# Three attention layers followed by a routed mixture of 32 experts

A Trainium2 kernel in raw Bass, and a series of changes to it. Each change is traced through the code, then its result is given.

The kernel runs three attention layers over 512 tokens and then a mixture of 32 experts with two results gathered per token. The sync engine streams dense weights through the `ring` slots and then expert weights through these, `bufA` and `bufB`, the tensor engine does matmuls and transposes into eight PSUM banks, and the scalar and vector engines evacuate them. Gpsimd scatters token rows into `xs`, which the scalar engine has zero-filled, loads one block of `SLOTS` rows per item, and at the end gathers results from `ys` into `ring[0]` and `ring[1]`. Items 0 to 31 alternate between two buffer parities; rows beyond an expert's 128 slots go to overflow items, whose number `n_over` is read at run time. Counted semaphores order all engines and DMAs.

## The inputs

The reference program's inputs, by name, type and shape:

~~~text
x: float32 [1, 512, 1024]
c: float32 [1, 1024]
positions: int32 [1, 512]
ada_w0: float32 [1024, 3072]
ada_b0: float32 [3072]
norm_g0: float32 [1024]
w_in0: float32 [1024, 4096]
lam_q1: float32 [64]
lam_k1: float32 [64]
lam_q2: float32 [64]
lam_k2: float32 [64]
subln_g: float32 [128]
w_out0: float32 [1024, 1024]
ada_w1: float32 [1024, 3072]
ada_b1: float32 [3072]
norm_g1: float32 [1024]
w_in1: float32 [1024, 1728]
q_a_norm_g: float32 [384]
w_q_b: float32 [384, 1536]
kv_a_norm_g: float32 [256]
w_kv_b: float32 [256, 2048]
w_out1: float32 [1024, 1024]
final_norm_g: float32 [1024]
c_2: float32 [1, 1024]
w_mod_2: float32 [1, 1024, 6144]
b_mod_2: float32 [1, 6144]
g_norm1_2: float32 [1, 1024]
w_in_2: float32 [1, 1024, 2560]
conv_w_2: float32 [1, 31, 512]
conv_b_2: float32 [1, 512]
conv_ln_g_2: float32 [1, 512]
conv_ln_b_2: float32 [1, 512]
w_out_2: float32 [1, 1024, 1024]
g_norm2_2: float32 [1, 1024]
w_router_group_2: float32 [1, 1024, 4]
b_router_group_2: float32 [1, 4]
w_router_expert_2: float32 [1, 1024, 32]
b_router_expert_2: float32 [1, 32]
w_exp_gate_2: float32 [1, 32, 1024, 512]
w_exp_up_2: float32 [1, 32, 1024, 512]
w_exp_down_2: float32 [1, 32, 512, 1024]
g_final_2: float32 [1024]
~~~

## The kernel

This version passes the check below. Parts that the changes do not touch are left out, as marked.

~~~python
import math
from contextlib import ExitStack
import numpy as np
import concourse.bass as bass
from concourse import mybir
F32 = mybir.dt.float32
I32 = mybir.dt.int32
ALU = mybir.AluOpType
ACT = mybir.ActivationFunctionType
AX = mybir.AxisListType
P = 128
T = 512
TT = T // P
D = 1024
KT = D // P
W = 512
EPS = 1e-6
HEADS = 8
NEG = -1e30
DA_DIM = 64
LAMBDA_INIT = 0.8 - 0.6 * math.exp(-0.3 * 0)
Q_LORA, KV_LORA, NOPE, ROPE, MLA_V = 384, 256, 128, 64, 128
MLA_SCALE = (NOPE + ROPE) ** -0.5
ALIBI_DIM = 64
TAPS = 31
PAD = TAPS - 1
CH = 4
GROUPS, PER_GROUP = 4, 8
EXPERTS = GROUPS * PER_GROUP
FF = 512
FT = FF // P
SLOTS = 128
MORE = T // SLOTS - 1
OVER = 2 * T // SLOTS
ITEMS = EXPERTS + OVER
R1 = dict(ada_b0=0, norm_g0=24, ada_b1=32, norm_g1=56, b_mod=64, g_norm1=112)
R1_ROWS = 120
R2 = dict(g_norm2=0, qa_g=8, kv_g=11, conv_b=13, ln_g=17, ln_b=21, c=25, c_2=33, subln_g=41)
R2_ROWS = 42
R3_ROWS = TAPS * CH
SOURCES = dict(ada_b0="ada_b0", norm_g0="norm_g0", ada_b1="ada_b1", norm_g1="norm_g1", b_mod="b_mod_2",
               g_norm1="g_norm1_2", g_norm2="g_norm2_2", qa_g="q_a_norm_g", kv_g="kv_a_norm_g", conv_b="conv_b_2",
               ln_g="conv_ln_g_2", ln_b="conv_ln_b_2", c="c", c_2="c_2", subln_g="subln_g")
K_IDENT, K_ROT, K_UPPER, K_ONES, K_INV = 0, 128, 256, 384, 512
K_IOTA4, K_IOTA32, K_ITEM = 513, 517, 549
K_COLS = 549 + OVER
TWO_PI = 2 * math.pi
PI_A = 6.28125
PI_B = float(np.float32(np.round((TWO_PI - PI_A) * 2 ** 22) / 2 ** 22))
PI_C = TWO_PI - PI_A - PI_B
ROUNDER = 12582912.0
PI_BELOW = 3.1415925
class Banks:
    def __init__(self, banks, filled, freed):
        self.banks, self.filled, self.freed, self.n = banks, filled, freed, 0
    def claim(self, pe):
        if self.n >= len(self.banks):
            pe.wait_ge(self.freed, self.n - len(self.banks) + 1)
        self.n += 1
        return self.banks[(self.n - 1) % len(self.banks)]
    def take(self, eng):
        self.n += 1
        eng.wait_ge(self.filled, self.n)
        return self.banks[(self.n - 1) % len(self.banks)]
class Steps:
    def __init__(self, eng, sem):
        self.eng, self.sem, self.n = eng, sem, 0
    def __call__(self, ins):
        ins.then_inc(self.sem, 1)
        self.n += 1
        return self.n
    def settle(self, n=None):
        n = self.n if n is None else n
        if n > 0:
            self.eng.wait_ge(self.sem, n)
def dense_stream():
    units = [("ada0", u) for u in range(4)] + [("win0", u) for u in range(8)]
    units += [("ada0", u) for u in (4, 5)] + [("wout0", u) for u in range(2)]
    units += [("ada1", u) for u in range(4)] + [("win1", u) for u in range(4)]
    units += [("wqb", u) for u in range(2)] + [("wkvb", 0)]
    units += [("ada1", u) for u in (4, 5)] + [("wout1", u) for u in range(2)]
    units += [("mod2", u) for u in range(4)] + [("win2", u) for u in (3, 4, 0, 1, 2)]
    units += [("mod2", u) for u in (4, 5)] + [("wout2", u) for u in range(2)]
    units += [("mod2", u) for u in range(6, 12)]
    return units
def fused_kernel(nc, a, out, xs, ys):
    with ExitStack() as ctx:
        def sb(name, shape, dt=F32):
            return ctx.enter_context(nc.sbuf_tensor(name, shape, dt))
        def sem(name):
            return ctx.enter_context(nc.semaphore(name))
        RING = 4
# ... lines 93 to 129 left out
        psum = [ctx.enter_context(nc.psum_tensor(f"bank{i}", [P, W], F32)) for i in range(8)]
# ... lines 131 to 134 left out
        def tok(buf, n=D, lo=0):
            return buf[:, lo:lo + TT * n].rearrange("p (t n) -> p t n", t=TT)
        def feat(buf, blocks=8, lo=0):
            return buf[:, lo:lo + blocks * T].rearrange("p (b n) -> p b n", b=blocks)
# ... lines 139 to 142 left out
        at = [0]
        def route_buf(*shape):
            n = math.prod(shape)
            view = bufE[:, at[0]:at[0] + n]
            at[0] += n
            return view if len(shape) == 1 else view.rearrange("p (a b) -> p a b", a=shape[0])
        NE = EXPERTS
# ... lines 150 to 177 left out
        N_IN = len(in_loads)
# ... lines 179 to 203 left out
        conv_ready, ln_ready, ln_sq = sem("conv_ready"), sem("layernorm_ready"), sem("ln_squares_ready")
        zero_ready, zeros_out = sem("zero_ready"), sem("zeros_stored")
        gexp_in, gexp_out = sem("router_exp_in"), sem("router_exp_out")
        mask_ready, dest_ready = sem("mask_ready"), sem("dest_ready")
        rows_out = sem("rows_scattered")
        e_in = [[sem(f"expert_{n}_loaded{p}") for n in ("gate", "up", "down")] for p in range(2)]
        xg_in = [sem(f"rows_loaded{p}") for p in range(2)]
        xg_read = sem("rows_transposed")
        xgT_ready = sem("rowsT_ready")
        gate_done, up_done, down_done = sem("gate_done"), sem("up_done"), sem("down_done")
        sg_ready, h_ready, y_ready = sem("silu_gate_ready"), sem("h_ready"), sem("y_ready")
        y_out = [sem(f"y_stored{p}") for p in range(2)]
        gath = sem("results_gathered")
        out_done = sem("out_stored")
        xg_scaled = sem("rows_scaled")
        pe_passed, pool_passed = sem("pe_passed_waits"), sem("pool_passed_waits")
        prod_ready = sem("out_ready")
        stream = dense_stream()
        def source(kind, u):
            if kind in ("ada0", "ada1"):
                w = a["ada_w0" if kind == "ada0" else "ada_w1"]
                return w[:, u * W:(u + 1) * W].rearrange("(k p) n -> p k n", p=P)
            if kind == "mod2":
                return a["w_mod_2"][0][:, u * W:(u + 1) * W].rearrange("(k p) n -> p k n", p=P)
            if kind == "win2":
                return a["w_in_2"][0][:, u * W:(u + 1) * W].rearrange("(k p) n -> p k n", p=P)
            if kind == "wout2":
                return a["w_out_2"][0][:, u * W:(u + 1) * W].rearrange("(k p) n -> p k n", p=P)
            if kind == "win1":
                lo = (0, 512, 704, 1216)[u]
                hi = (512, 704, 1216, 1728)[u]
                return a["w_in1"][:, lo:hi].rearrange("(k p) n -> p k n", p=P)
            if kind == "wqb":
                return a["w_q_b"][:, u * 768:(u + 1) * 768].rearrange("(k p) n -> p k n", p=P)
            if kind == "wkvb":
                return a["w_kv_b"].rearrange("(k p) n -> p k n", p=P)
            w = a[{"win0": "w_in0", "wout0": "w_out0", "wout1": "w_out1"}[kind]]
            return w[:, u * W:(u + 1) * W].rearrange("(k p) n -> p k n", p=P)
# ... lines 242 to 248 left out
        def wqb_views(n):
            slot = ring[n % RING]
            return (slot[:, 0:3 * 4 * NOPE].rearrange("p (k h c) -> p k h c", k=3, h=4),
                    slot[:, 3 * 4 * NOPE:3 * 4 * (NOPE + ROPE)].rearrange("p (k h c) -> p k h c", k=3, h=4))
        def unit_arrival(n):
            return 16 * sum(len(unit_parts(m)) for m in range(n % RING, n + 1, RING))
        def unit_view(n):
            kt, cols = source(*stream[n]).shape[1:]
            return ring[n % RING][:, 0:kt * cols].rearrange("p (k n) -> p k n", k=kt)
        e_slot = [[ring[0], ring[1], ring[2]], [ring[3], bufA, bufB]]
        e_up = [[e_slot[p][j][:, :].rearrange("p (k n) -> p k n", k=KT) for j in range(2)] for p in range(2)]
        e_down = [e_slot[p][2][:, :].rearrange("p (k n) -> p k n", k=FT) for p in range(2)]
        xg = [bufD[0:SLOTS, p * D:(p + 1) * D] for p in range(2)]
        y_sb = [bufD[0:SLOTS, (2 + p) * D:(3 + p) * D] for p in range(2)]
        xgT = [hT[:, 2 * p:2 * p + 2, :].rearrange("p b n -> p (b n)").rearrange("p (k s) -> p k s", k=KT) for p in range(2)]
        xg_t = hT[:, 4:6, :].rearrange("p b n -> p (b n)").rearrange("p (k s) -> p k s", k=KT)
        BANK_K = W // SLOTS
        hTe = [mix[:, p, 0:FT * SLOTS].rearrange("p (f s) -> p f s", f=FT) for p in range(2)]
        sg = [probsT[:, p, 0:FT * SLOTS] for p in range(2)]
        wg_d = a["w_exp_gate_2"][0]
        wu_d = a["w_exp_up_2"][0]
        wd_d = a["w_exp_down_2"][0]
        block = ctx.enter_context(nc.Block())
        @block.sync
        def _(sp):
            for n in range(len(stream)):
                if n >= RING:
                    sp.wait_ge(unit_used, n - RING + 1)
                for dst, src in unit_parts(n):
                    sp.dma_start(dst, src).then_inc(w_in[n % RING], 16)
            def load_expert(p, e):
                for j, w in enumerate((wg_d, wu_d, wd_d)):
                    src = w[bass.ds(e, 1), :, :].rearrange("o (k p) n -> p (o k) n", p=P)
                    dst = e_up[p][j] if j < 2 else e_down[p]
                    sp.dma_start(dst, src).then_inc(e_in[p][j], 16)
            n_dense = len(stream)
            for p in range(2):
                for j, w in enumerate((wg_d, wu_d, wd_d)):
                    slot = 3 * p + j
                    if slot < RING:
                        last = max(n for n in range(n_dense) if n % RING == slot)
                        sp.wait_ge(unit_used, last + 1)
                    dst = e_up[p][j] if j < 2 else e_down[p]
                    sp.dma_start(dst, w[p].rearrange("(k p) n -> p k n", p=P)).then_inc(e_in[p][j], 16)
            with sp.Fori(1, EXPERTS // 2) as i:
                for p in range(2):
                    for j, w in enumerate((wg_d, wu_d, wd_d)):
                        sp.wait_ge((gate_done, up_done, down_done)[j], 2 * i + p - 1)
                        src = w[bass.ds(2 * i + p, 1), :, :].rearrange("o (k p) n -> p (o k) n", p=P)
                        dst = e_up[p][j] if j < 2 else e_down[p]
                        sp.dma_start(dst, src).then_inc(e_in[p][j], 16)
            sp.wait_ge(dest_ready, 1)
            n_over = sp.value_load(over_ids[0:1, OVER:OVER + 1], min_val=0, max_val=OVER)
            with sp.If(n_over > 0), sp.Fori(0, n_over) as k:
                sp.wait_ge(down_done, EXPERTS + k)
                e = sp.value_load(over_ids[0:1, bass.ds(k, 1)], min_val=0, max_val=EXPERTS - 1)
                load_expert(0, e)
            for tt in range(TT):
                sp.wait_ge(prod_ready, tt + 1)
                sp.dma_start(out[0][tt * P:(tt + 1) * P, :], bufA[:, tt * D:(tt + 1) * D]).then_inc(out_done, 16)
            sp.wait_ge(out_done, 16 * TT)
        @block.tensor
        def _(pe):
            act_banks = Banks(psum[0:4], act_filled, act_freed)
            tr_banks = Banks(psum[4:6], tr_filled, tr_freed)
            dve_banks = Banks(psum[6:8], dve_filled, dve_freed)
            unit = [0]
            mm = nc.tensor.matmul
            def open_unit(kind):
                n = unit[0]
# ... lines 319 to 322 left out
            def modulate(kind, count, layer):
                bank = dve_banks.claim(pe)
                for u in range(count):
                    w = open_unit(kind)
                    for j in range(4):
                        for k in range(KT):
                            last = mm(bank[:, 4 * u + j:4 * u + j + 1], w[:, k, j * P:(j + 1) * P],
                                      silu_c[:, 8 * layer + k:8 * layer + k + 1], start=(k == 0), stop=(k == KT - 1))
# ... lines 331 to 336 left out
            def transposes(banks, filled, pieces):
                bank = banks.claim(pe)
                for i, piece in enumerate(pieces):
                    last = nc.tensor.transpose(bank[:, i * P:(i + 1) * P], piece, ident)
                last.then_inc(filled, 1)
# ... lines 342 to 362 left out
            def close_unit(filled, banks):
                pe.wait_ge(filled, banks.n)
                pe.sem_inc(unit_used, 1)
            rope_jobs = [0]
            def rotate(src):
                rope_jobs[0] += 1
                bank = dve_banks.claim(pe)
                mm(bank[:, :], rot, src, start=True, stop=True).then_inc(dve_filled, 1)
            def gate_broadcast(n):
                pe.wait_ge(gatecols_ready, n + 1)
# ... lines 373 to 383 left out
            def attention(base, score, width, weights, ready, pv, splits):
                n_steps = TT * HEADS
                tr_base = tr_banks.n
                def scores(i):
                    for c in range(splits):
                        bank = act_banks.claim(pe)
                        score(bank, i // HEADS, i % HEADS, c).then_inc(act_filled, 1)
                def flip(i):
                    pe.wait_ge(ready, base[1] + i + 1)
                    transposes(tr_banks, tr_filled, [weights(i)[:, j * P:(j + 1) * P] for j in range(width(i // HEADS) // P)])
                def output(i):
                    pe.wait_ge(tr_freed, tr_base + i + 1)
                    bank = dve_banks.claim(pe)
                    pv(bank, i // HEADS, i % HEADS, probsT[:, i % 2, :]).then_inc(dve_filled, 1)
                scores(0)
                scores(1)
                for i in range(n_steps):
                    if i + 2 < n_steps:
                        scores(i + 2)
                    flip(i)
                    if i >= 1:
                        output(i - 1)
                output(n_steps - 1)
            pe.wait_ge(s_in, N_IN * 16)
            for rows, n in ((bufD[:, 0:P], R1_ROWS), (bufD[:, P:2 * P], R2_ROWS), (bufD[:, 2 * P:3 * P], R3_ROWS)):
                bank = act_banks.claim(pe)
                nc.tensor.transpose(bank[:, 0:n], rows[0:n, :], ident[0:n, 0:n]).then_inc(act_filled, 1)
            pe.wait_ge(silu_ready, 1)
            modulate("ada0", 4, 0)
# ... lines 413 to 435 left out
            def score0(bank, t, h, c):
                r = slice(DA_DIM * c, DA_DIM * (c + 1))
                return mm(bank[:, :], A8[r, h, t * P:(t + 1) * P], B8[r, h, :], start=True, stop=True)
# ... lines 439 to 493 left out
            def score1(bank, t, h, c):
                mm(bank[:, :], hT[:, h, t * P:(t + 1) * P], A8[:, h, :], start=True, stop=False)
                r = slice(ROPE * (h % 2), ROPE * (h % 2) + ROPE)
                return mm(bank[:, :], E5[r, h // 2, t * P:(t + 1) * P], E5[r, 4, :], start=False, stop=True)
# ... lines 498 to 532 left out
            def score2(bank, t, h, c):
                r = slice(ALIBI_DIM * (h % 2), ALIBI_DIM * (h % 2 + 1))
                n = P * (t + 1)
                return mm(bank[:, 0:n], A8[r, h // 2, t * P:(t + 1) * P], A8[r, 4 + h // 2, 0:n], start=True, stop=True)
# ... lines 537 to 548 left out
            pe.wait_ge(oT_ready, 16 + 8)
            project_out("wout2", hT)
            modulate("mod2", 4, 1)
            norm_transposes(3)
            bank = dve_banks.claim(pe)
            R = GROUPS + EXPERTS
            for t in range(TT):
                for k in range(KT):
                    last = mm(bank[:, t * R:(t + 1) * R], hT[:, k, t * P:(t + 1) * P], w_router[:, k, :],
                              start=(k == 0), stop=(k == KT - 1))
            last.then_inc(dve_filled, 1)
            pe.wait_ge(mask_ready, 1)
            bank = dve_banks.claim(pe)
            for t in range(TT + 1):
# ... lines 563 to 565 left out
                if t < TT:
                    last = mm(o, upper, mask_v[:, t, :], start=(t == 0), stop=True)
            last.then_inc(dve_filled, 1)
            modulate("mod2", 2, 1)
            gate_broadcast(3)
            pe.wait_ge(act_freed, act_banks.n)
            pe.wait_ge(tr_freed, tr_banks.n)
            pe.wait_ge(dve_freed, dve_banks.n)
            def flip_rows(p, loads, n, first=False):
                pe.wait_ge(xg_in[p], loads)
                if not first:
                    pe.wait_ge(xgT_ready, n)
                pe.sem_inc(pe_passed, 1)
                for k in range(KT):
                    col = k % BANK_K * SLOTS
                    last = nc.tensor.transpose(psum[k // BANK_K][:, col:col + SLOTS], xg[p][:, k * P:(k + 1) * P],
                                               ident[0:SLOTS, 0:SLOTS])
                last.then_inc(xg_read, 1)
            def item(p, loads, n, first=False, ahead=None):
                for j, (role, done) in enumerate(((2, gate_done), (3, up_done))):
                    pe.wait_ge(e_in[p][j], loads)
                    if j == 0:
                        pe.wait_ge(xgT_ready, n + 1)
                        if not first:
                            pe.wait_ge(sg_ready, n)
                    elif not first:
                        pe.wait_ge(h_ready, n)
                    for f in range(FT):
                        for k in range(KT):
                            last = mm(psum[role][:, f * SLOTS:(f + 1) * SLOTS], e_up[p][j][:, k, f * P:(f + 1) * P],
                                      xgT[p][:, k, :], start=(k == 0), stop=(k == KT - 1))
                    last.then_inc(done, 1)
                if ahead is not None:
                    ahead()
                pe.wait_ge(e_in[p][2], loads)
                pe.wait_ge(h_ready, n + 1)
                if not first:
                    pe.wait_ge(y_ready, n)
                for half in range(2):
                    for f in range(FT):
                        last = mm(psum[4 + 2 * p + half][0:SLOTS, :], hTe[p][:, f, :],
                                  e_down[p][:, f, half * W:(half + 1) * W], start=(f == 0), stop=(f == FT - 1))
                last.then_inc(down_done, 1)
            flip_rows(0, 16, 0, first=True)
            item(0, 16, 0, first=True, ahead=lambda: flip_rows(1, 16, 1))
            item(1, 16, 1, ahead=lambda: flip_rows(0, 32, 2))
            with pe.Fori(1, EXPERTS // 2 - 1) as i:
                item(0, 16 * i + 16, 2 * i, ahead=lambda: flip_rows(1, 16 * i + 16, 2 * i + 1))
                item(1, 16 * i + 16, 2 * i + 1, ahead=lambda: flip_rows(0, 16 * i + 32, 2 * i + 2))
            half_n = EXPERTS // 2
            item(0, 16 * half_n, EXPERTS - 2, ahead=lambda: flip_rows(1, 16 * half_n, EXPERTS - 1))
            item(1, 16 * half_n, EXPERTS - 1)
            pe.wait_ge(dest_ready, 1)
            n_over = pe.value_load(over_ids[0:1, OVER:OVER + 1], min_val=0, max_val=OVER)
            with pe.If(n_over > 0), pe.Fori(0, n_over) as k:
                flip_rows(0, 16 * half_n + 16 + 16 * k, EXPERTS + k)
                item(0, 16 * half_n + 16 + 16 * k, EXPERTS + k)
        @block.scalar
        def _(act):
            steps = Steps(act, act_step)
            act_banks = Banks(psum[0:4], act_filled, act_freed)
            tr_banks = Banks(psum[4:6], tr_filled, tr_freed)
            fn = nc.scalar.activation
            act.dma_start(x[:, :, :], a["x"][0].rearrange("(t p) d -> p t d", p=P)).then_inc(s_xin, 16)
            for dst, src in in_loads:
                act.dma_start(dst, src).then_inc(s_in, 16)
            act.dma_start(norm_row[:, :], a["final_norm_g"].unsqueeze(0).to_broadcast([P, D])).then_inc(norm_row_in, 16)
            def evac(banks, freed, dst, cols, func=ACT.Copy, **kw):
                bank = banks.take(act)
                return fn(dst, bank[:, 0:cols], func, **kw)
            def squares(n, need_x):
                if need_x is None:
                    act.wait_ge(s_xin, 16)
                else:
                    act.wait_ge(x_ready, need_x)
                for t in range(TT):
                    fn(C_tok[:, t, :], x[:, t, :], ACT.Square, accum_out=ss[:, t:t + 1]).then_inc(squares_ready, 1)
            def norm_evac(n, shift):
                act.wait_ge(aff_ready, n + 1)
                for k in range(0, KT, 2):
                    bank = act_banks.take(act)
                    fn(hT[:, k, :], bank[:, :], ACT.Identity, bias=mods[:, k:k + 1],
                       scale=aff[:, k:k + 1]).then_inc(act_freed, 1)
                act.wait_ge(act_freed, act_banks.n)
                act.sem_inc(hT_act, 4)
            def gate_evac(n):
                for half in range(2):
                    bank = act_banks.take(act)
                    fn(gate_row[:, half * W:(half + 1) * W], bank[:, :], ACT.Copy).then_inc(act_freed, 1)
                act.wait_ge(act_freed, act_banks.n)
                act.sem_inc(gate_ready, 1)
            def attention(base, width, splits, scale, stage):
                n_steps = TT * HEADS
                def exps(i):
                    act.wait_ge(max_ready, base + i + 1)
                    for c in range(splits):
                        bank = act_banks.take(act)
                        w = width(i // HEADS)
                        j = splits * i + c
                        ins = fn(probs[:, stage(i, c), 0:w], bank[:, 0:w], ACT.Exp, bias=negmax[:, j:j + 1],
                                 scale=scale, accum_out=sums[:, j:j + 1])
                        ins.then_inc(act_freed, 1)
                    act.wait_ge(act_freed, act_banks.n)
                    act.sem_inc(exp_ready, 1)
                def copy_T(i):
                    bank = tr_banks.take(act)
                    w = width(i // HEADS)
                    fn(probsT[:, i % 2, 0:w], bank[:, 0:w], ACT.Copy).then_inc(tr_freed, 1)
                exps(0)
                for i in range(n_steps):
                    if i + 1 < n_steps:
                        exps(i + 1)
                    copy_T(i)
            def outputs_T(dst, scales, n):
                for k in range(n):
                    bank = tr_banks.take(act)
                    fn(dst[:, k, :], bank[:, :], ACT.Copy, scale=scales(k)).then_inc(tr_freed, 1)
                act.wait_ge(tr_freed, tr_banks.n)
                act.sem_inc(oT_ready, n)
# ... lines 685 to 696 left out
            for f in range(16):
                bank = act_banks.take(act)
                if f >= 3:
                    act.wait_ge(rope_ready, f - 2)
                fn(probs[:, f % 3, :], bank[:, :], ACT.Copy, scale=0.125 if f < 8 else 1.0).then_inc(act_freed, 1)
                act.wait_ge(act_freed, act_banks.n)
                act.sem_inc(raw_ready, 1)
            for u in range(2):
                for t in range(TT):
                    bank = act_banks.take(act)
                    fn(D_tok[:, t, u * W:(u + 1) * W], bank[:, :], ACT.Silu).then_inc(act_freed, 1)
            act.wait_ge(act_freed, act_banks.n)
            act.sem_inc(z_ready, 1)
            act.wait_ge(zero_ready, 1)
            xs_flat = xs.rearrange("(p m) d -> p (m d)", p=P).rearrange("p (a b) -> p a b", b=P)
            act.dma_start(xs_flat, zero[:, :].unsqueeze(1).to_broadcast([P, xs_flat.shape[1], P])).then_inc(zeros_out, 16)
            ys_flat = ys[EXPERTS * SLOTS:, :].rearrange("(p m) d -> p (m d)", p=P).rearrange("p (a b) -> p a b", b=P)
            act.dma_start(ys_flat, zero[:, :].unsqueeze(1).to_broadcast([P, ys_flat.shape[1], P])).then_inc(zeros_out, 16)
            attention(0, lambda t: T, 2, 1.0, lambda i, c: 2 * (i % 2) + c)
            gate_evac(0)
            steps(fn(tiny[:, 4:5], col2[:, R2["subln_g"]:R2["subln_g"] + 1], ACT.Copy, scale=1.0 - LAMBDA_INIT))
            steps.settle()
            outputs_T(A8, lambda k: tiny[:, 4:5], 8)
            squares(1, 1)
            norm_evac(1, 0)
            latents = tok(bufA, 768)
            for u, (lo, cols) in enumerate(((0, 512), (512, 192))):
# ... lines 724 to 734 left out
            for b in range(6):
                bank = tr_banks.take(act)
                kw = {} if b == 5 else {"scale": col2[:, R2["qa_g"] + b:R2["qa_g"] + b + 1]}
                fn(B8[:, b, :], bank[:, :], ACT.Copy, **kw).then_inc(tr_freed, 1)
            act.wait_ge(tr_freed, tr_banks.n)
            act.sem_inc(nT_ready, 6)
            pair = 0
            for u in range(2):
                for j in range(6):
                    bank = act_banks.take(act)
                    if j < 4:
                        fn(hT[:, 4 * u + j, :], bank[:, :], ACT.Copy).then_inc(act_freed, 1)
                        continue
                    if pair == 3:
                        act.wait_ge(rope_ready, 16 + 2)
                    fn(probs[:, pair % 3, :], bank[:, :], ACT.Copy).then_inc(act_freed, 1)
                    act.wait_ge(act_freed, act_banks.n)
                    act.sem_inc(raw_ready, 1)
# ... lines 753 to 764 left out
            act.wait_ge(norm_row_used, 1)
            act.dma_start(norm_row[:, :], a["g_final_2"].unsqueeze(0).to_broadcast([P, D])).then_inc(norm_row_in, 16)
            norm_evac(2, 0)
            for j in range(CH):
# ... lines 769 to 775 left out
            for u in range(3):
                for j in range(4):
                    bank = act_banks.take(act)
                    dst = A8[:, 4 * u + j, :] if u < 2 else v2[:, j, :]
                    fn(dst, bank[:, :], ACT.Copy, scale=0.125 if u == 0 else 1.0).then_inc(act_freed, 1)
            act.wait_ge(act_freed, act_banks.n)
            act.sem_inc(qk_ready, 12)
            for j in range(CH):
                bank = tr_banks.take(act)
                fn(hT[:, 4 + j, :], bank[:, :], ACT.Silu, bias=col2[:, R2["ln_b"] + j:R2["ln_b"] + j + 1],
                   scale=col2[:, R2["ln_g"] + j:R2["ln_g"] + j + 1]).then_inc(tr_freed, 1)
            act.wait_ge(tr_freed, tr_banks.n)
            act.sem_inc(oT_ready, CH)
            attention(64, lambda t: P * (t + 1), 1, 1.0, lambda i, c: i % 2)
            gate_evac(2)
            outputs_T(hT, lambda k: 1.0, 4)
            squares(4, 4)
            norm_evac(3, 0)
            act.wait_ge(gexp_in, 1)
            fn(rt_gexp, rt_gexp, ACT.Exp).then_inc(gexp_out, 1)
            act.wait_ge(gexp_in, 2)
            fn(rt_d, rt_d, ACT.Exp).then_inc(gexp_out, 1)
            gate_evac(3)
            def item(p, n, stores, first=False):
                act.wait_ge(gate_done, n + 1)
                if not first:
                    act.wait_ge(h_ready, n - 1)
                fn(sg[p], psum[2][:, 0:FT * SLOTS], ACT.Silu).then_inc(sg_ready, 1)
                act.wait_ge(down_done, n + 1)
                if not first:
                    act.wait_ge(y_out[p], stores)
                steps(fn(y_sb[p][:, 0:W], psum[4 + 2 * p][0:SLOTS, :], ACT.Copy))
                fn(y_sb[p][:, W:D], psum[5 + 2 * p][0:SLOTS, :], ACT.Copy).then_inc(y_ready, 1)
                act.wait_ge(y_ready, n + 1)
                act.dma_start(ys[bass.ds(n * SLOTS, SLOTS), :], y_sb[p]).then_inc(y_out[p], 16)
            item(0, 0, 0, first=True)
            item(1, 1, 0, first=True)
            with act.Fori(1, EXPERTS // 2) as i:
                item(0, 2 * i, 16 * i)
                item(1, 2 * i + 1, 16 * i)
            act.wait_ge(dest_ready, 1)
            act.wait_ge(zeros_out, 32)
            n_over = act.value_load(over_ids[0:1, OVER:OVER + 1], min_val=0, max_val=OVER)
            with act.If(n_over > 0), act.Fori(0, n_over) as k:
                item(0, EXPERTS + k, 8 * EXPERTS + 16 * k)
            for t in range(TT):
                act.wait_ge(x_ready, 5 + t)
                fn(bufC[:, t * D:(t + 1) * D], x[:, t, :], ACT.Square, accum_out=ss[:, t:t + 1]).then_inc(squares_ready, 1)
        @block.gpsimd
        def _(pool):
            steps = Steps(pool, pool_step)
            gp = nc.gpsimd
            steps(gp.memset(half_neg[:, :], -0.5))
            gp.memset(zero[:, :], 0.0).then_inc(zero_ready, 1)
            def rstd(cols, width):
                s, p0, p1, p2 = ss[:, 0:cols], pw[:, 0, 0:cols], pw[:, 1, 0:cols], pw[:, 2, 0:cols]
# ... lines 832 to 843 left out
            def norm_rstd(width=D, cols=TT, arrivals=TT):
                nonlocal count
                count += arrivals
                pool.wait_ge(squares_ready, count)
                rstd(cols, width)
            norm_rstd()
            for t in range(TT):
                norm_rstd(128, 8, 1)
            norm_rstd()
            norm_rstd(1, 8, 1)
            norm_rstd()
            norm_rstd()
            norm_rstd(W, 4, 1)
            norm_rstd()
            pool.wait_ge(dest_ready, 1)
            pool.wait_ge(zeros_out, 32)
            for t in range(TT):
                for k in range(2):
                    gp.indirect_dma_start(xs[:, :], bass.IndirectOffsetOnAxis(ap=dest[:, k, t:t + 1], axis=0),
                                          C_tok[:, t, :], None).then_inc(rows_out, 16)
            pool.wait_ge(rows_out, 16 * 2 * TT)
            def load_rows(p, n):
                gp.dma_start(xg[p], xs[bass.ds(n * SLOTS, SLOTS), :]).then_inc(xg_in[p], 16)
            load_rows(0, 0)
            load_rows(1, 1)
            with pool.Fori(1, EXPERTS // 2) as i:
                for p in range(2):
                    pool.wait_ge(xg_read, 2 * i + p - 1)
                    load_rows(p, 2 * i + p)
            n_over = pool.value_load(over_ids[0:1, OVER:OVER + 1], min_val=0, max_val=OVER)
            with pool.If(n_over > 0), pool.Fori(0, n_over) as k:
                pool.wait_ge(xg_read, EXPERTS + k)
                load_rows(0, EXPERTS + k)
            pool.wait_ge(y_out[0], 8 * EXPERTS + 16 * n_over)
            pool.wait_ge(y_out[1], 8 * EXPERTS)
            pool.sem_inc(pool_passed, 1)
            for t in range(TT):
                for k in range(2):
                    gp.indirect_dma_start(ring[k][:, t * D:(t + 1) * D], None, ys[:, :],
                                          bass.IndirectOffsetOnAxis(ap=dest[:, k, t:t + 1], axis=0)).then_inc(gath, 16)
            norm_rstd()
        @block.vector
        def _(dve):
            steps = Steps(dve, dve_step)
            dve_banks = Banks(psum[6:8], dve_filled, dve_freed)
            act_banks = Banks(psum[0:4], act_filled, act_freed)
            v = nc.vector
            def chain(ins):
                steps(ins)
                steps.settle()
            rstds = [0]
            def wait_rstd():
                rstds[0] += 1
                dve.wait_ge(rstd_ready, rstds[0])
            def first_of(values, best, n, iota, hits, cands, hot, idx):
                bb = lambda c: c.unsqueeze(2).to_broadcast([P, TT, n])
                ib = iota.unsqueeze(1).to_broadcast([P, TT, n])
                chain(v.tensor_tensor(hits, values, bb(best), ALU.is_ge))
                chain(v.scalar_tensor_tensor(out=cands, in0=hits, scalar=-100.0, in1=ib, op0=ALU.mult, op1=ALU.add))
# ... lines 903 to 905 left out
            def route():
# ... lines 907 to 912 left out
                v.tensor_tensor(logits, bank[:, 0:TT * n].rearrange("p (t n) -> p t n", t=TT),
                                b_router[:, :].unsqueeze(1).to_broadcast([P, TT, n]), ALU.add).then_inc(dve_freed, 1)
                dve.wait_ge(dve_freed, dve_banks.n)
                g_log, e_log = logits[:, :, 0:GROUPS], logits[:, :, GROUPS:]
# ... lines 917 to 998 left out
            def scale_x(n):
                wait_rstd()
                for t in range(TT):
                    v.tensor_scalar(C_tok[:, t, :], x[:, t, :], ss[:, t:t + 1], None, ALU.mult).then_inc(xn_ready, 1)
# ... lines 1003 to 1009 left out
            def norm_evac():
                for k in range(1, KT, 2):
                    bank = dve_banks.take(dve)
                    v.tensor_scalar(hT[:, k, :], bank[:, :], aff[:, k:k + 1], mods[:, k:k + 1],
                                    ALU.mult, ALU.add).then_inc(dve_freed, 1)
                dve.wait_ge(dve_freed, dve_banks.n)
                dve.sem_inc(hT_dve, 4)
# ... lines 1017 to 1045 left out
            def attention(base, splits, maxima, combine, post):
                n_steps = TT * HEADS
                def maxes(i):
                    banks = [act_banks.take(dve) for _ in range(splits)]
                    maxima(i, banks)
                maxes(0)
                for i in range(n_steps):
                    if i + 1 < n_steps:
                        maxes(i + 1)
                    if combine is not None:
                        combine(i)
                    if i >= 2:
                        post(i - 2)
                post(n_steps - 2)
                post(n_steps - 1)
            def skip(n):
                act_banks.n += n
# ... lines 1063 to 1160 left out
            def maxima1(i, banks):
                chain(v.tensor_reduce(negmax[:, i:i + 1], banks[0][:, :], AX.X, ALU.max, negate=True))
                v.tensor_scalar(negmax[:, i:i + 1], negmax[:, i:i + 1], MLA_SCALE, None, ALU.mult).then_inc(max_ready, 1)
# ... lines 1164 to 1173 left out
            def post_with_exp(base, post):
                def run(i):
                    dve.wait_ge(exp_ready, base + i + 1)
                    post(i)
                return run
# ... lines 1179 to 1194 left out
            U = bufC[:, 0:CH * (T + PAD)].rearrange("p (c n) -> p c n", c=CH)
# ... lines 1196 to 1233 left out
            def maxima2(i, banks):
                t, h = i // HEADS, i % HEADS
                n = P * (t + 1)
                chain(v.tensor_tensor(banks[0][:, 0:n], banks[0][:, 0:n], alibi[:, h, T - n:T], ALU.add))
                v.tensor_reduce(negmax[:, i:i + 1], banks[0][:, 0:n], AX.X, ALU.max, negate=True).then_inc(max_ready, 1)
            attn2 = tok(bufD, W)
            def post2(i):
# ... lines 1241 to 1254 left out
            norm_evac()
            chain(v.tensor_copy(shift2[:, :], mods[:, 0:8]))
            route()
            gate_columns(3, R1["b_mod"] + 40)
            def flip(p, n, first=False):
                dve.wait_ge(xg_read, n + 1)
                if not first:
                    dve.wait_ge(up_done, n - 1)
                    dve.wait_ge(xgT_ready, n)
                shift_b = shift2[:, :].unsqueeze(2).to_broadcast([P, KT, SLOTS])
                for b in range(2):
                    ks = slice(b * BANK_K, (b + 1) * BANK_K)
                    v.tensor_tensor(xg_t[:, ks, :], psum[b][:, :].rearrange("p (k s) -> p k s", k=BANK_K),
                                    aff[:, ks].unsqueeze(2).to_broadcast([P, BANK_K, SLOTS]), ALU.mult).then_inc(xg_scaled, 1)
                dve.wait_ge(xg_scaled, 2 * n + 2)
                v.tensor_tensor(xgT[p], xg_t, shift_b, ALU.add).then_inc(xgT_ready, 1)
            def swiglu(p, n, first=False):
                dve.wait_ge(sg_ready, n + 1)
                dve.wait_ge(up_done, n + 1)
                if not first:
                    dve.wait_ge(down_done, n - 1)
                v.tensor_tensor(hTe[p], sg[p].rearrange("p (f s) -> p f s", f=FT),
                                psum[3][:, 0:FT * SLOTS].rearrange("p (f s) -> p f s", f=FT), ALU.mult).then_inc(h_ready, 1)
            flip(0, 0, first=True)
            swiglu(0, 0, first=True)
            dve.wait_ge(xgT_ready, 1)
            flip(1, 1, first=True)
            swiglu(1, 1, first=True)
            flip(0, 2)
            with dve.Fori(1, EXPERTS // 2 - 1) as i:
                swiglu(0, 2 * i)
                flip(1, 2 * i + 1)
                swiglu(1, 2 * i + 1)
                flip(0, 2 * i + 2)
            swiglu(0, EXPERTS - 2)
            flip(1, EXPERTS - 1)
            swiglu(1, EXPERTS - 1)
            n_over = dve.value_load(over_ids[0:1, OVER:OVER + 1], min_val=0, max_val=OVER)
            with dve.If(n_over > 0), dve.Fori(0, n_over) as k:
                flip(0, EXPERTS + k)
                swiglu(0, EXPERTS + k)
            dve.wait_ge(gate_ready, 4)
            dve.wait_ge(gath, 16 * 2 * TT)
            for t in range(TT):
                y0, y1 = ring[0][:, t * D:(t + 1) * D], ring[1][:, t * D:(t + 1) * D]
                chain(v.tensor_scalar(y0, y0, wts[:, 0, t:t + 1], None, ALU.mult))
                chain(v.scalar_tensor_tensor(out=y0, in0=y1, scalar=wts[:, 1, t:t + 1], in1=y0, op0=ALU.mult, op1=ALU.add))
                chain(v.tensor_tensor(y0, y0, gate_row[:, :], ALU.mult))
# ... lines 1303 to 1309 left out
def constants():
    k = np.zeros((P, K_COLS), np.float32)
    k[:, K_IDENT:K_IDENT + P] = np.eye(P)
    half = ROPE // 2
    for m in range(P):
        if m % ROPE < half:
            k[m + half, K_ROT + m] = -1.0
        else:
            k[m - half, K_ROT + m] = 1.0
    k[:, K_UPPER:K_UPPER + P] = np.triu(np.ones((P, P)), 1)
    k[:, K_ONES:K_ONES + P] = 1.0
    inv = np.array([10000.0 ** (-i / half) for i in range(half)]).astype(np.float32)
    k[:, K_INV] = np.tile(inv, P // half)
    k[:, K_IOTA4:K_IOTA4 + GROUPS] = np.arange(GROUPS)
    k[:, K_IOTA32:K_IOTA32 + EXPERTS] = np.arange(EXPERTS)
    k[:, K_ITEM:K_ITEM + OVER] = np.arange(OVER)
    return k
def alibi_table():
    q = np.arange(P)[:, None]
    dist = q - (np.arange(T)[None, :] - (T - P))
    windows = np.zeros((P, T))
    for window, dil in ((128, 1), (512, 4), (2048, 16)):
        windows += (dist >= 0) & (dist <= window) & (dist % dil == 0)
    count = np.where(windows > 0, np.log(np.maximum(windows, 1)), NEG)
    slopes = 2.0 ** (-8.0 * np.arange(1, HEADS + 1) / HEADS)
    table = np.where(windows[:, None, :] > 0, -slopes[None, :, None] * dist[:, None, :] + count[:, None, :], NEG)
    return np.ascontiguousarray(table.reshape(P, HEADS * T).astype(np.float32))
_INS = ["x", "c", "positions", "ada_w0", "ada_b0", "norm_g0", "w_in0", "lam_q1", "lam_k1", "lam_q2", "lam_k2", "subln_g",
        "w_out0", "ada_w1", "ada_b1", "norm_g1", "w_in1", "q_a_norm_g", "w_q_b", "kv_a_norm_g", "w_kv_b", "w_out1",
# ... lines 1339 to 1341 left out
def kernel(**inputs):
    import concourse.bacc as bacc
    from concourse.bass_utils import run_bass_kernel_spmd
    nc = bacc.Bacc("TRN2", target_bir_lowering=False, num_devices=1)
# ... lines 1346 to 1349 left out
    for name, value in given.items():
        arrays[f"in_{name}"] = value
        aps[name] = nc.dram_tensor(f"in_{name}", value.shape, mybir.dt.from_np(value.dtype), kind="ExternalInput").ap()
    out = nc.dram_tensor("out_0", (1, T, D), F32, kind="ExternalOutput").ap()
    xs = nc.dram_tensor("expert_rows", (ITEMS * SLOTS, D), F32, kind="Internal").ap()
    ys = nc.dram_tensor("expert_results", (ITEMS * SLOTS, D), F32, kind="Internal").ap()
# ... lines 1356 to 1359 left out
~~~

## The check

Each version is built for the chip and then run in the instruction-level simulator with its race detector on. The run must end, and the outputs must be finite and agree with the reference within bounds. A version can fail by a data race (a PSUM bank conflict among them), a semaphore race, a deadlock, NaN or inf, wrong values, a read of memory that it has not written, or a refusal by the build. The simulator fills memory that was never written with NaN and refuses most reads of bytes that still belong to an earlier tile.

## Change 1, to the kernel above

~~~diff
--- before.py
+++ after.py
@@ -299,7 +299,7 @@
                         sp.dma_start(dst, src).then_inc(e_in[p][j], 16)
             sp.wait_ge(dest_ready, 1)
             n_over = sp.value_load(over_ids[0:1, OVER:OVER + 1], min_val=0, max_val=OVER)
-            with sp.If(n_over > 0), sp.Fori(0, n_over) as k:
+            with sp.Fori(0, n_over) as k:
                 sp.wait_ge(down_done, EXPERTS + k)
                 e = sp.value_load(over_ids[0:1, bass.ds(k, 1)], min_val=0, max_val=EXPERTS - 1)
                 load_expert(0, e)
@@ -617,7 +617,7 @@
             item(1, 16 * half_n, EXPERTS - 1)
             pe.wait_ge(dest_ready, 1)
             n_over = pe.value_load(over_ids[0:1, OVER:OVER + 1], min_val=0, max_val=OVER)
-            with pe.If(n_over > 0), pe.Fori(0, n_over) as k:
+            with pe.Fori(0, n_over) as k:
                 flip_rows(0, 16 * half_n + 16 + 16 * k, EXPERTS + k)
                 item(0, 16 * half_n + 16 + 16 * k, EXPERTS + k)
         @block.scalar
@@ -816,7 +816,7 @@
             act.wait_ge(dest_ready, 1)
             act.wait_ge(zeros_out, 32)
             n_over = act.value_load(over_ids[0:1, OVER:OVER + 1], min_val=0, max_val=OVER)
-            with act.If(n_over > 0), act.Fori(0, n_over) as k:
+            with act.Fori(0, n_over) as k:
                 item(0, EXPERTS + k, 8 * EXPERTS + 16 * k)
             for t in range(TT):
                 act.wait_ge(x_ready, 5 + t)
@@ -871,7 +871,7 @@
                     pool.wait_ge(xg_read, 2 * i + p - 1)
                     load_rows(p, 2 * i + p)
             n_over = pool.value_load(over_ids[0:1, OVER:OVER + 1], min_val=0, max_val=OVER)
-            with pool.If(n_over > 0), pool.Fori(0, n_over) as k:
+            with pool.Fori(0, n_over) as k:
                 pool.wait_ge(xg_read, EXPERTS + k)
                 load_rows(0, EXPERTS + k)
             pool.wait_ge(y_out[0], 8 * EXPERTS + 16 * n_over)
@@ -1290,7 +1290,7 @@
             flip(1, EXPERTS - 1)
             swiglu(1, EXPERTS - 1)
             n_over = dve.value_load(over_ids[0:1, OVER:OVER + 1], min_val=0, max_val=OVER)
-            with dve.If(n_over > 0), dve.Fori(0, n_over) as k:
+            with dve.Fori(0, n_over) as k:
                 flip(0, EXPERTS + k)
                 swiglu(0, EXPERTS + k)
             dve.wait_ge(gate_ready, 4)
~~~

The change removes the `If(n_over > 0)` guard on all five engines, leaving `Fori(0, n_over)` alone around the overflow items. Two things are to be checked: whether `Fori(0, n_over)` runs its body no times on every engine when `n_over` is zero, and whether the waits after the loops, such as those on `y_out[0]` and `gath`, are met for every value of `n_over`.

With no expert above 128 rows, `n_over` is 0. `Fori` decides at its back edge, so `If(n_over > 0)` was the only test ahead of the body. Without it all five engines run k = 0. The sync engine waits for `down_done` at 32 and loads an expert into `ring[0]`, `ring[1]` and `ring[2]`. The tensor engine transposes item 32's rows, and its gate matmuls read `ring[0]` as `e_up[0][0]`.

After its loop gpsimd waits for `y_out[0]` at 8 · 32 + 16 · 0 = 256 and `y_out[1]` at 256. Items 0 to 31 make 16 stores of 16 on each, so both waits are met without item 32, whose store would bring 272. `gath` also gets its 8 · 16 = 128. The waits are met, but too early.

The newest tensor work behind them is item 31's down matmul, the 32nd `down_done`. Item 32's gate matmuls come later. The gathers write `ring[0][:, t * D:(t + 1) * D]` with no wait ordering them after those reads: a race on `ring[0]`.

Verdict: it fails with a data race.

Result: the version failed with a data race.

~~~text
RaceCondition: Single-core race (core 0)
WRITE(ring0) without proper synchronization with prior op READ(ring0) which is PE instruction #5339, but this WRITE is only synchronized with PE instructions through #5330. The current op is SDMA packets on SWDGE queue 0 (qPoolDynamic) engines 0,1,2,3,4,5,6,7,8,9,10,11,12,13,14,15 (#41 on engine 0).
Prior Instruction I-4528 :  PE Matmult wait:S[silu_gate_ready]>=R[PE_tmp_4511] out=[dt.float32@bank2_set:[[512, 128], [1, 128]]] in=[dt.float32@hT_set:[[4096, 128], [1, 128]], dt.float32@ring0_set:[[4096, 128], [1, 128]]] start_tensor_calc=True stop_tensor_calc=False tile_size=(128, 128) tile_position=(0, 0) 
[cut]
~~~

## Change 2, to the kernel above

~~~diff
--- before.py
+++ after.py
@@ -299,7 +299,7 @@
                         sp.dma_start(dst, src).then_inc(e_in[p][j], 16)
             sp.wait_ge(dest_ready, 1)
             n_over = sp.value_load(over_ids[0:1, OVER:OVER + 1], min_val=0, max_val=OVER)
-            with sp.If(n_over > 0), sp.Fori(0, n_over) as k:
+            with sp.Fori(0, n_over) as k:
                 sp.wait_ge(down_done, EXPERTS + k)
                 e = sp.value_load(over_ids[0:1, bass.ds(k, 1)], min_val=0, max_val=EXPERTS - 1)
                 load_expert(0, e)
@@ -816,7 +816,7 @@
             act.wait_ge(dest_ready, 1)
             act.wait_ge(zeros_out, 32)
             n_over = act.value_load(over_ids[0:1, OVER:OVER + 1], min_val=0, max_val=OVER)
-            with act.If(n_over > 0), act.Fori(0, n_over) as k:
+            with act.Fori(0, n_over) as k:
                 item(0, EXPERTS + k, 8 * EXPERTS + 16 * k)
             for t in range(TT):
                 act.wait_ge(x_ready, 5 + t)
@@ -871,7 +871,7 @@
                     pool.wait_ge(xg_read, 2 * i + p - 1)
                     load_rows(p, 2 * i + p)
             n_over = pool.value_load(over_ids[0:1, OVER:OVER + 1], min_val=0, max_val=OVER)
-            with pool.If(n_over > 0), pool.Fori(0, n_over) as k:
+            with pool.Fori(0, n_over) as k:
                 pool.wait_ge(xg_read, EXPERTS + k)
                 load_rows(0, EXPERTS + k)
             pool.wait_ge(y_out[0], 8 * EXPERTS + 16 * n_over)
@@ -1290,7 +1290,7 @@
             flip(1, EXPERTS - 1)
             swiglu(1, EXPERTS - 1)
             n_over = dve.value_load(over_ids[0:1, OVER:OVER + 1], min_val=0, max_val=OVER)
-            with dve.If(n_over > 0), dve.Fori(0, n_over) as k:
+            with dve.Fori(0, n_over) as k:
                 flip(0, EXPERTS + k)
                 swiglu(0, EXPERTS + k)
             dve.wait_ge(gate_ready, 4)
~~~

The change removes the `If(n_over > 0)` guard around the overflow loop on the sync, scalar, gpsimd and vector engines and keeps it on the tensor engine. Two things are to be checked: whether an unguarded `Fori(0, n_over)` runs its body no times when `n_over` is zero, and whether the guarded tensor loop and the four unguarded loops process the same items for every `n_over`.

With no expert above 128 rows, `n_over` is 0. `Fori` decides at its back edge, so sync, scalar, gpsimd and vector each enter the body once, at k = 0. The tensor engine's `If` skips it. For `n_over` above 0 all five process the same items; at 0, four engines start item 32 and the tensor engine ends with item 31.

The sync engine passes `sp.wait_ge(down_done, EXPERTS + k)` at 32, and `load_expert(0, e)` writes `ring[0]`, taking `e_in[0][0]` from 256 to 272. Gpsimd finds `xg_read` at 32, and both `y_out` waits ask for 256, which items 0 to 31 supply. Its gathers then write `ring[0]`. The latest wait on `e_in[0][0]` behind them is the tensor engine's, for 256. The Trainium skill, "DMA: Bandwidth & Descriptors", orders DMAs only through a waited completion count, so the two writes to `ring[0]` race.

A second fault follows: scalar waits for `gate_done` at 33 and vector for `xg_read` at 33, while both stop at 32. Gpsimd needs neither engine's next step, so its gathers come before that stall is complete.

Verdict: it fails with a data race.

Result: the version failed with a data race.

~~~text
RaceCondition: Single-core race (core 0)
WRITE(ring0) without proper synchronization with prior op WRITE(ring0) that updates expert_gate_loaded0 to 272, but this WRITE only waited on expert_gate_loaded0 >= 256. Both are SDMA packets (numbered per (queue, engine) ring, over the whole run, in the order their producers registered them): prior is packets on HWDGE queue of SP (qSPDynamicHW) engines 0,1,2,3,4,5,6,7,8,9,10,11,12,13,14,15 (#156 on engine 0); current is packets on SWDGE queue 0 (qPoolDynamic) engines 0,1,2,3,4,5,6,7,8,9,10,11,12,13,14,15 (#41 on engine 0): different DMA queues, and nothing but a waited semaphore orders packet [cut]
[cut]
~~~

## Change 3, to the kernel above

~~~diff
--- before.py
+++ after.py
@@ -607,7 +607,7 @@
                                   e_down[p][:, f, half * W:(half + 1) * W], start=(f == 0), stop=(f == FT - 1))
                 last.then_inc(down_done, 1)
             flip_rows(0, 16, 0, first=True)
-            item(0, 16, 0, first=True, ahead=lambda: flip_rows(1, 16, 1))
+            item(0, 16, 0, first=True, ahead=lambda: flip_rows(1, 16, 1, first=True))
             item(1, 16, 1, ahead=lambda: flip_rows(0, 32, 2))
             with pe.Fori(1, EXPERTS // 2 - 1) as i:
                 item(0, 16 * i + 16, 2 * i, ahead=lambda: flip_rows(1, 16 * i + 16, 2 * i + 1))
@@ -856,7 +856,7 @@
             norm_rstd(W, 4, 1)
             norm_rstd()
             pool.wait_ge(dest_ready, 1)
-            pool.wait_ge(zeros_out, 32)
+            pool.wait_ge(zeros_out, 16)
             for t in range(TT):
                 for k in range(2):
                     gp.indirect_dma_start(xs[:, :], bass.IndirectOffsetOnAxis(ap=dest[:, k, t:t + 1], axis=0),
~~~

The change drops the tensor engine's `xgT_ready` wait from the second `flip_rows` call and lowers gpsimd's wait on `zeros_out` from 32 to 16. Two things are to be checked: whether `zeros_out` at 16 means the zero fill of `xs` has landed before the scatter, and whether `flip(0, 0)` has read `psum[0]` and `psum[1]` before that call transposes into them.

The scalar engine issues the `xs_flat` fill, then the `ys_flat` fill, each adding 16, so the first fill's full increment is 16. Both span 128 partitions and use 16 DMA engines. By the Trainium skill, "DMA: Bandwidth & Descriptors", an engine consumes its ring in order and its semaphore write lands after its earlier writes. A count of 16 could lack an engine's `xs` share only if another were a whole `ys` share, 256 KiB, ahead. The 24 MiB take about 70 µs at 358 GB/s; weight loads share the engines, but by the same page each engine round-robins between its rings, and about 50 MiB of weights, `ada1` to `wout2`, must come through before `squares(4, 4)`. Gpsimd's wait stands behind the `norm_rstd()` fed by `squares(4, 4)`, after three attentions whose 224 activations exceed 100 µs. On this estimate the `xs` fill has likely landed. The `ys` fill touches only `ys[EXPERTS * SLOTS:]`; overflow stores there still follow the scalar engine's own wait for 32, and gathers of those rows follow the stores.

`item(0, 16, 0, ...)` waits for `xgT_ready` at `n + 1` = 1 before its gate matmuls and calls `ahead()` after the up matmuls. That increment sits on `flip(0, 0)`'s `ALU.add`, behind `dve.wait_ge(xg_scaled, 2 * n + 2)` = 2, one for each read of `psum[0]` and `psum[1]`. The dropped wait repeated one already passed.

Verdict: it passes the check.

Result: the version passed the check.

## Change 4, to the kernel above

~~~diff
--- before.py
+++ after.py
@@ -856,7 +856,7 @@
             norm_rstd(W, 4, 1)
             norm_rstd()
             pool.wait_ge(dest_ready, 1)
-            pool.wait_ge(zeros_out, 32)
+            pool.wait_ge(zeros_out, 16)
             for t in range(TT):
                 for k in range(2):
                     gp.indirect_dma_start(xs[:, :], bass.IndirectOffsetOnAxis(ap=dest[:, k, t:t + 1], axis=0),
@@ -871,12 +871,11 @@
                     pool.wait_ge(xg_read, 2 * i + p - 1)
                     load_rows(p, 2 * i + p)
             n_over = pool.value_load(over_ids[0:1, OVER:OVER + 1], min_val=0, max_val=OVER)
-            with pool.If(n_over > 0), pool.Fori(0, n_over) as k:
+            with pool.Fori(0, n_over) as k:
                 pool.wait_ge(xg_read, EXPERTS + k)
                 load_rows(0, EXPERTS + k)
             pool.wait_ge(y_out[0], 8 * EXPERTS + 16 * n_over)
             pool.wait_ge(y_out[1], 8 * EXPERTS)
-            pool.sem_inc(pool_passed, 1)
             for t in range(TT):
                 for k in range(2):
                     gp.indirect_dma_start(ring[k][:, t * D:(t + 1) * D], None, ys[:, :],
~~~

The change lowers gpsimd's `zeros_out` wait to 16, removes its `If` around the overflow loop, and deletes its `pool_passed` increment before the gathers. Two things are to be checked: whether both `y_out` waits hold every gather from `ys` until all stores have landed without that increment, and whether `zeros_out` at 16 means the zero fill of `xs` has landed before the scatter.

`y_out[0]` gains 16 per even or overflow item, `y_out[1]` 16 per odd one. `act.wait_ge(y_out[p], stores)` keeps one store in flight on each, so 256 + 16 · `n_over` and 256 mean every store has landed. Both waits precede the first gather in gpsimd's program. The deleted `pool.sem_inc(pool_passed, 1)` came after them and added to a counter that no printed line waits on.

With `n_over` at 0 the bare `Fori`, deciding at its back edge, runs once. `xg_read` stands at 32, and `load_rows(0, EXPERTS + k)` copies filled `xs` rows into `xg[0]`, last read for item 30. The tensor engine's guarded loop skips them, and `y_out[0]` is still awaited at 256.

The `xs` fill is the first to add to `zeros_out`, and its full increment is 16. Each DMA engine takes its `xs` share before its `ys` share, so a count of 16 could lack an `xs` share only if another engine were a whole `ys` share ahead. Both fills, 24 MiB or about 70 µs at 358 GB/s, are issued before `attention(0, ...)`; gpsimd's wait follows the norm fed by `squares(4, 4)`, over 100 µs of activations later. On this estimate the scatter likely finds `xs` filled. Overflow stores to `ys`, and so the gathers of their rows, still follow the scalar engine's own wait for 32, which covers the `ys` fill.

Verdict: it passes the check.

Result: the version passed the check.

## Change 5, to the kernel above

~~~diff
--- before.py
+++ after.py
@@ -789,6 +789,9 @@
             attention(64, lambda t: P * (t + 1), 1, 1.0, lambda i, c: i % 2)
             gate_evac(2)
             outputs_T(hT, lambda k: 1.0, 4)
+            act.wait_ge(zero_ready, 1)
+            xs_flat = xs.rearrange("(p m) d -> p (m d)", p=P).rearrange("p (a b) -> p a b", b=P)
+            act.dma_start(xs_flat, zero[:, :].unsqueeze(1).to_broadcast([P, xs_flat.shape[1], P])).then_inc(zeros_out, 16)
             squares(4, 4)
             norm_evac(3, 0)
             act.wait_ge(gexp_in, 1)
@@ -814,9 +817,8 @@
                 item(0, 2 * i, 16 * i)
                 item(1, 2 * i + 1, 16 * i)
             act.wait_ge(dest_ready, 1)
-            act.wait_ge(zeros_out, 32)
             n_over = act.value_load(over_ids[0:1, OVER:OVER + 1], min_val=0, max_val=OVER)
-            with act.If(n_over > 0), act.Fori(0, n_over) as k:
+            with act.Fori(0, n_over) as k:
                 item(0, EXPERTS + k, 8 * EXPERTS + 16 * k)
             for t in range(TT):
                 act.wait_ge(x_ready, 5 + t)
~~~

The change issues a further zero fill of `xs` after the third attention, and removes the scalar engine's `zeros_out` wait and its `If` around the overflow loop. Two things are to be checked: whether gpsimd's wait for 32 on `zeros_out` means every fill of `xs` has landed before the scatter, and whether overflow stores to `ys` stay ordered after the zero fill of `ys`.

Three fills now add to `zeros_out`: `xs` and `ys` before `attention(0, ...)`, and `xs` again after `outputs_T(hT, lambda k: 1.0, 4)`, for 48 in all. Gpsimd waits for 32, which the first two supply alone. The wait added with the third, on `zero_ready`, was met near the start. It writes all 40 · 128 = 5120 rows, 20 MiB, on the scalar engine's queue, while the scatter writes rows of `xs` from gpsimd's queue. The Trainium skill, "DMA: Bandwidth & Descriptors", gives no order between queues except a waited completion count, and nobody waits for 48. Zeros and token rows race on `xs`.

For `n_over` above 0, item 32's store follows `gate_done`, `flip_rows`, `xg_in` and the scatter, hence gpsimd's wait for the same 32 that the scalar engine gave up.

The bare `Fori` holds a second fault: deciding at its back edge, it runs once at `n_over` = 0 and awaits `gate_done` at 33, while the guarded tensor engine stops at 32. That lies behind items 0 to 31, which need the scatter, so the race is met first.

Verdict: it fails with a data race.

Result: the version failed with a data race.

~~~text
RaceCondition: Single-core race (core 0)
WRITE(expert_rows) without proper synchronization with prior op WRITE(expert_rows) that updates zeros_stored to 48, but this WRITE only waited on zeros_stored >= 32. Both are SDMA packets (numbered per (queue, engine) ring, over the whole run, in the order their producers registered them): prior is packets on HWDGE queue of Activation (qActDynamicHW) engines 0,1,2,3,4,5,6,7,8,9,10,11,12,13,14,15 (#32 on engine 0); current is packet #0 on SWDGE queue 0 (qPoolDynamic) engine 0: different DMA queues, and nothing but a waited semaphore orders packets across queues. Remedy: wait the earlier DMA's s [cut]
[cut]
~~~
